# A change to a kernel

A Trainium2 kernel in Tile. Each change is traced through the code before it is run; then its result is given, and at the end why.

## The inputs

From the reference program:

~~~python
D_MODEL = 1024
BATCH = 1
SEQ = 512
DEPTH = 1
CHUNK = 64
N_META = 16
HEAD_DIM = 64
D_RW = D_MODEL // 2
H_RW = D_RW // HEAD_DIM
D_FX = D_MODEL // 2
H_FX = D_FX // HEAD_DIM
LORA_W = 64
LORA_A = 64
LORA_G = 128
D_FF = 4 * D_MODEL
QBLK = 128
C_RW = 3 * D_RW + LORA_W + LORA_A + LORA_G
C_FX = 3 * D_FX + H_FX
C_GATE = 2 * D_MODEL
C_IN = C_RW + C_FX + C_GATE
NORM_EPS = 1e-6
GN_EPS = 64e-5
DECAY_OFFSET = 0.5
kernel_name = "rwkv7_fox_gated_hybrid_trunk"
_drawn_inputs = setup_inputs
def setup_inputs(seed: int = 0) -> dict:
    key = jax.random.key(seed)
    ks = jax.random.split(key, 26)
    nrm = lambda k, shape, s: jax.random.normal(k, shape, jnp.float32) * s
    L = DEPTH
    return {
        "x": nrm(ks[0], (BATCH, SEQ, D_MODEL), 1.0),
        "meta": nrm(ks[1], (N_META, D_MODEL), 1.0),
        "norm_mix": 1.0 + nrm(ks[2], (L, D_MODEL), 0.02),
        "w_in": nrm(ks[3], (L, D_MODEL, C_IN), D_MODEL ** -0.5),
        "b_gate": nrm(ks[4], (L, C_GATE), 0.1),
        "b_f": 1.0 + nrm(ks[5], (L, H_FX), 0.5),
        "tm_mu": jax.random.uniform(ks[6], (L, C_RW), jnp.float32),
        "w0": jax.random.uniform(ks[7], (L, D_RW), jnp.float32, -4.0, 1.0),
        "w_lora_up": nrm(ks[8], (L, LORA_W, D_RW), LORA_W ** -0.5),
        "a0": nrm(ks[9], (L, D_RW), 0.1),
        "a_lora_up": nrm(ks[10], (L, LORA_A, D_RW), LORA_A ** -0.5),
        "g_lora_up": nrm(ks[11], (L, LORA_G, D_RW), LORA_G ** -0.5),
        "k_k": 0.85 + nrm(ks[12], (L, D_RW), 0.05),
        "k_a": 1.0 + nrm(ks[13], (L, D_RW), 0.05),
        "r_k": nrm(ks[14], (L, H_RW, HEAD_DIM), 0.1),
        "lnx_g": 1.0 + nrm(ks[15], (L, D_RW), 0.02),
        "lnx_b": nrm(ks[16], (L, D_RW), 0.02),
        "q_gain": 1.0 + nrm(ks[17], (L, HEAD_DIM), 0.02),
        "k_gain": 1.0 + nrm(ks[18], (L, HEAD_DIM), 0.02),
        "w_out_rw": nrm(ks[19], (L, D_RW, D_MODEL), D_RW ** -0.5),
        "w_out_fx": nrm(ks[20], (L, D_FX, D_MODEL), D_FX ** -0.5),
        "w_o": nrm(ks[21], (L, D_MODEL, D_MODEL), D_MODEL ** -0.5),
        "norm_mlp": 1.0 + nrm(ks[22], (L, D_MODEL), 0.02),
        "w_up": nrm(ks[23], (L, D_MODEL, D_FF), D_MODEL ** -0.5),
        "w_down": nrm(ks[24], (L, D_FF, D_MODEL), D_FF ** -0.5),
    }
def setup_inputs(seed=0):
    import zlib
    import numpy as np
    out = dict(_drawn_inputs(seed))
    spreads = {}
    factors = {'norm_mix': 3.954,
     'b_gate': 3.612,
     'a0': 4.921,
     'k_k': 64.0,
     'k_a': 3.592,
     'lnx_g': 186.686,
     'lnx_b': 196.254,
     'q_gain': 38.164,
     'k_gain': 38.022,
     'norm_mlp': 12.945}
    for name, (base, spread) in spreads.items():
        noise = np.random.default_rng([zlib.crc32(name.encode()), seed]).standard_normal(out[name].shape)
        drawn = base * np.exp(spread * noise) if base else spread * noise
        out[name] = __import__('jax').numpy.asarray(drawn.astype(out[name].dtype))
    for name, factor in factors.items():
        out[name] = (out[name] * factor).astype(out[name].dtype)
    return out
~~~

## The kernel

This version passes the check below.

~~~python
import math
from contextlib import ExitStack
import concourse.bass as bass
import concourse.tile as tile
from concourse import mybir
from concourse._compat import with_exitstack
F32 = mybir.dt.float32
F32R = mybir.dt.float32r
BF16 = mybir.dt.bfloat16
I32 = mybir.dt.int32
AF = mybir.ActivationFunctionType
ALU = mybir.AluOpType
AX = mybir.AxisListType
PSUM = bass.MemoryType.PSUM
DRAM = bass.MemoryType.DRAM
T = 528
NM = 16
S = 512
TP = 576
PADT = TP - T
NCH = 9
NBG = 16
HOLD = ["inv0"]*8+["inv1"]*8
GB = 2
HT = T // 2
KB = 8
CDEC = math.exp(-0.5)
C_MU = 0
C_W0 = 14
C_A0 = 18
C_KK = 22
C_KA = 26
C_RK = 30
C_LG = 34
C_LB = 38
C_QG = 42
C_KG = 43
C_BG = 44
C_BF = 60
C_GN = 61
N_PAR = 69
B_LORA = 0
B_GD = 1
B_FL = 2
B_PAIR = 3
B_GATE = 3 + 24
def bc(ap, dim, n):
    shape = list(ap.shape)
    shape.insert(dim, n)
    return ap.unsqueeze(dim).to_broadcast(shape)
@with_exitstack
def kernel_body(ctx, tc, ht, x, win, par, cst, gain, lora, wout, wo, wup, wdn, out, dbg=None):
    nc = tc.nc
    dbg = dbg or {}
    mm = nc.tensor.matmul
    act = nc.scalar.activation
    V, G, A = nc.vector, nc.gpsimd, nc.scalar
    def dump(name, ap):
        if name in dbg:
            nc.sync.dma_start(dbg[name], ap)
    cp = ctx.enter_context(tc.tile_pool(name="cp", bufs=1))
    wp = ctx.enter_context(tc.tile_pool(name="wp", bufs=2))
    dr = ctx.enter_context(tc.tile_pool(name="dr", bufs=1, space=DRAM))
    xs = []
    cs = cp.tile([128, 4, 128], F32, name="cs")
    pr = cp.tile([128, N_PAR], F32, name="pr")
    ident, ones_blk, tmask, cmask = (cs[:, i, :] for i in range(4))
    pr1 = cp.tile([128, 14], F32, name="pr1")
    prh = cp.tile([128, 4, 4], F32, name="prh")
    qg8 = cp.tile([128, 1], F32, name="qg8")
    eps = cp.tile([128, 1], F32, name="eps")
    smask = cp.tile([128, NCH, 64], BF16, name="smask")
    def rsqrt(x, pool, tag, shape, iters=3):
        y = pool.tile(shape, F32, name=tag + "y", tag=tag + "y")
        w = pool.tile(shape, F32, name=tag + "w", tag=tag + "w")
        V.tensor_scalar(y.bitcast(I32), x.bitcast(I32), -0.5, float(0x5F3759DF), ALU.mult, ALU.add)
        c = 1.0
        for _ in range(iters):
            V.tensor_tensor(w, x, y, ALU.mult)
            V.tensor_tensor(w, w, y, ALU.mult)
            V.scalar_tensor_tensor(y, w, 3.0 * c * c, y, ALU.subtract, ALU.mult)
            c = -2.0 * c ** 3
        V.tensor_scalar(y, y, 1.0 / c, None, ALU.mult)
        return y
    def load_h(src, low, tag, bufs, behind=None):
        raw = wp.tile([128, 512], F32, name=tag + "raw", bufs=bufs[0])
        nc.sync.dma_start(raw, src)
        hi = wp.tile([128, 512], F32R, name=tag + "hi", bufs=bufs[1])
        lo = wp.tile([128, 512], F32R, name=tag + "lo", bufs=bufs[2])
        c = A.copy(hi, raw)
        if behind is not None:
            after(c, behind)
        low.tensor_tensor(lo, raw, hi.bitcast(F32), ALU.subtract)
        return hi, lo
    def load_w(src, low=V):
        return [load_h(src[:, 512 * j:512 * j + 512], low, "w", (3, 3, 3)) for j in range(2)]
    def wk(w, k):
        return [x[:, 128 * (k % 4):128 * (k % 4) + 128] for x in w[k // 4]]
    def after(ins, prev):
        tc.add_manual_dep(ins.ins, prev.ins.name, mybir.DependencyInfo(mybir.DependencyClass.NoSync, mybir.DependencyReason.DATA),
                          reason="one accumulation at a time")
    def pinned(prev):
        p = nc.scalar.preload_act_table_set("natural_log_exp_and_others")
        after(p, prev)
        return p
    def split(hi, lo, x):
        A.copy(hi, x)
        V.tensor_tensor(lo, x, hi.bitcast(F32), ALU.subtract)
    def passes(w, x):
        return ((w[0], x[0]), (w[0], x[1]), (w[1], x[0]))
    yp = ctx.enter_context(tc.tile_pool(name="yp", bufs=1))
    y_rw = yp.tile([128, 4, S], F32, name="y_rw")
    y_fx = yp.tile([128, 4, S], F32, name="y_fx")
    gates_d = [dr.tile([128, S], F32, name=f"gd{i}") for i in range(16)]
    with ExitStack() as st:
        up = st.enter_context(tc.tile_pool(name="up", bufs=1))
        ps = st.enter_context(tc.tile_pool(name="ps", bufs=2, space=PSUM))
        def ppj(name="ppj"):
            return ps.tile([128, 512], F32, name=name, tag="pj", bufs=2)
        def pat(name="pat"):
            return ps.tile([128, 512], F32, name=name, tag="at", bufs=2)
        def psm(name="psm"):
            return ps.tile([128, 512], F32, name=name, tag="sm", bufs=3)
        def pbg(name="pbg"):
            return ps.tile([128, 512], F32, name=name, tag="bg", bufs=1)
        uhi = up.tile([128, KB, T], F32R, name="uhi")
        ulo = up.tile([128, KB, T], F32R, name="ulo")
        U = (uhi, ulo)
        V.memset(eps, 1e-6)
        nc.scalar.preload_act_table_set("natural_log_exp_and_others")
        with tc.tile_pool(name="xp", bufs=2) as xp:
            ones = xp.tile([128, 128], F32, name="ones", bufs=1)
            V.memset(ones, 1.0)
            xt = xp.tile([128, 2, KB, HT], F32, name="xt", bufs=1)
            for t in range(2):
                for c in range(4):
                    nc.sync.dma_start(xt[:, t, 2 * c:2 * c + 2, :].rearrange("p a b -> p (a b)"), ht[t, c])
                if t == 0:
                    nc.sync.dma_start(pr, par)
                    w_first = load_w(win[B_FL], G)
            nc.sync.dma_start(cs.rearrange("p a b -> p (a b)"), cst)
            rss = []
            for t in range(2):
                pq = psm("pss")[:, :HT]
                for c in range(4):
                    sq = xp.tile([128, 2, HT], F32, name="sq", bufs=3)
                    act(sq, xt[:, t, 2 * c:2 * c + 2, :], AF.Square)
                    if c == 0:
                        acc = xp.tile([128, HT], F32, name="acc")
                        V.tensor_tensor(acc, sq[:, 0, :], sq[:, 1, :], ALU.add)
                    else:
                        for k in range(2):
                            V.tensor_tensor(acc, acc, sq[:, k, :], ALU.add)
                mm(pq, ones, acc, start=True, stop=True)
                rs = xp.tile([128, HT], F32, name="rs")
                act(rs, pq, AF.Ln, bias=eps, scale=1.0 / 1024)
                act(rs, rs, AF.Exp, scale=-0.5)
                rss.append(rs)
            for t in range(2):
                tk = slice(HT * t, HT * t + HT)
                for c in range(4):
                    for k in range(2 * c, 2 * c + 2):
                        V.scalar_tensor_tensor(xt[:, t, k, :], xt[:, t, k, :], pr[:, C_GN + k:C_GN + k + 1], rss[t], ALU.mult, ALU.mult)
                    kk = slice(2 * c, 2 * c + 2)
                    A.copy(uhi[:, kk, tk], xt[:, t, kk, :])
                    (V, G)[c % 2].tensor_tensor(ulo[:, kk, tk], xt[:, t, kk, :], uhi[:, kk, tk].bitcast(F32), ALU.subtract)
        V.tensor_scalar(pr1, pr[:, C_MU:C_MU + 14], -1.0, 1.0, ALU.mult, ALU.add)
        V.tensor_scalar(prh[:, 0, :], pr[:, C_W0:C_W0 + 4], 0.5, None, ALU.mult)
        V.tensor_scalar(prh[:, 1, :], pr[:, C_A0:C_A0 + 4], 0.5, None, ALU.mult)
        V.tensor_scalar(prh[:, 2, :], pr[:, C_KA:C_KA + 4], 0.5, None, ALU.mult)
        V.tensor_scalar(prh[:, 3, :], pr[:, C_KA:C_KA + 4], -0.5, 1.0, ALU.mult, ALU.add)
        V.tensor_scalar(qg8, pr[:, C_QG:C_QG + 1], 0.125, None, ALU.mult)
        G.memset(smask, 1.0)
        G.memset(smask[:, :, 0:1], 0.0)
        def proj(blk, evac, parts=((0, HT), (HT, T)), w=None):
            w = w or load_w(win[blk], G)
            for a0, a1 in parts:
                po = ppj("pj")[:, :a1 - a0]
                n = 0
                for k in range(KB):
                    for a, b in passes(wk(w, k), U):
                        mm(po, a, b[:, k, a0:a1], start=n == 0, stop=n == 23)
                        n += 1
                evac(po, slice(a0, a1))
        SEQ = ((NM, T),)
        rp = st.enter_context(tc.tile_pool(name="rp", bufs=1))
        def tshift(blk, dst):
            tm = rp.tile([128, 1 + T], F32, name="tm")
            V.memset(tm[:, 0:1], 0.0)
            def evac(po, sl):
                act(tm[:, sl.start + 1:sl.stop + 1], po, AF.Copy, scale=pr[:, C_MU + blk:C_MU + blk + 1])
                V.scalar_tensor_tensor(dst[:, sl], po, pr1[:, blk:blk + 1], tm[:, sl], ALU.mult, ALU.add)
            return evac
        fF = rp.tile([8, T], F32, name="fF", tag="lc")
        fF_d = dr.tile([8, T], F32, name="fF_d")
        f0 = rp.tile([8, T], F32, name="f0", tag="tha")
        f1 = rp.tile([8, T], F32, name="f1", tag="sq")
        proj(B_FL, lambda po, sl: act(f0[:, sl], po[:8], AF.Identity, bias=pr[:8, C_BF:C_BF + 1]), w=w_first)
        V.scalar_tensor_tensor(f1, f0, -1.0, f0, ALU.mult, ALU.max)
        act(f1, f1, AF.Exp, scale=-1.0)
        act(f1, f1, AF.Ln, bias=1.0)
        V.scalar_tensor_tensor(f1, f0, 0.0, f1, ALU.min, ALU.subtract)
        V.memset(f0, 1.0)
        V.tensor_tensor_scan(fF, f0, f1, 0.0, ALU.mult, ALU.add)
        nc.sync.dma_start(fF_d, fF)
        dump("F", fF)
        lhi = cp.tile([128, 2, T], F32R, name="lhi")
        llo = cp.tile([128, 2, T], F32R, name="llo")
        for blk in (B_LORA, B_GD):
            lf = rp.tile([128, TP], F32, name="lf", tag="okk")
            proj(blk, tshift(12 + blk, lf))
            if blk == B_LORA:
                act(lf[:64, :T], lf[:64, :T], AF.Tanh)
            else:
                act(lf[:, :T], lf[:, :T], AF.Tanh, scale=0.5)
                V.tensor_scalar(lf[:, :T], lf[:, :T], 0.5, 0.5, ALU.mult, ALU.add)
            split(lhi[:, blk, :], llo[:, blk, :], lf[:, :T])
        fp = st.enter_context(tc.tile_pool(name="fp", bufs=1))
        Tt = rp.tile([128, 2, NCH, 64], F32, name="Tt")
        G.memset(Tt, 0.0)
        def fox_features(p):
            def normed(blk, parts, gcol, name, aug, off):
                f = fp.tile([128, T], F32, name="ff", tag="ff")
                sq = fp.tile([128, T], F32, name="fsq", tag="fsq")
                def evac(po, sl):
                    s_ = act(sq[:, sl], po, AF.Square)
                    V.tensor_copy(f[:, sl], po)
                    pq = pat("pssq")[:, :sl.stop - sl.start]
                    mm(pq, ones_blk, sq[:, sl], start=True, stop=True)
                    pin = pinned(s_)
                    after(act(sq[:, sl], pq, AF.Ln, bias=eps, scale=1.0 / 64), pin)
                proj(blk, evac, parts)
                c0 = parts[0][0]
                act(sq[:, c0:], sq[:, c0:], AF.Exp, scale=-0.5)
                tiles = []
                for e in range(2):
                    hs = slice(64 * e, 64 * e + 64)
                    t = fp.tile([66, T - c0], F32, name=f"{name}{e}")
                    V.scalar_tensor_tensor(t[:64, :], f[hs, c0:], gcol[hs], sq[hs, c0:], ALU.mult, ALU.mult)
                    G.memset(t[64:66, :], off)
                    nc.sync.dma_start(t[aug:aug + 1, :], fF_d[2 * p + e:2 * p + e + 1, c0:])
                    tiles.append(t)
                return tiles
            b0 = B_PAIR + 6 * p
            q = normed(b0, SEQ, qg8, "qa", 64, -1.0)
            k = normed(b0 + 1, ((0, HT), (HT, T)), pr[:, C_KG:C_KG + 1], "ka", 65, 1.0)
            vf = fp.tile([128, T], F32, name="vf", tag="ff")
            proj(b0 + 2, lambda po, sl: A.copy(vf[:, sl], po))
            vt = fp.tile([128, 4, 128], F32, name="vt")
            vm = fp.tile([16, 128], F32, name="vm")
            pv = pat("pv")
            for j in range(4):
                nc.tensor.transpose(pv[:, 128 * j:128 * j + 128], vf[:, NM + 128 * j:NM + 128 * j + 128], ident)
            A.copy(vt.rearrange("p a b -> p (a b)"), pv)
            pvm = pat("pvm")
            nc.tensor.transpose(pvm[:16, :128], vf[:, :NM], ident)
            A.copy(vm, pvm[:16, :128])
            return q, k, vt, vm
        def attention(p, q, k, vt, vm):
            for i in range(4):
                n = NM + 128 * (i + 1)
                for e in range(2):
                    parts = [(0, n)] if n <= 512 else [(0, n - 256), (n - 256, n)]
                    scs, nms = [], []
                    for a, b in parts:
                        sc = pat("psc")[:, :b - a]
                        mm(sc, q[e][:, 128 * i:128 * i + 128], k[e][:, a:b], start=True, stop=True)
                        if b == n:
                            V.tensor_tensor(sc[:, b - a - 128:], sc[:, b - a - 128:], cmask, ALU.add)
                        nm = fp.tile([128, 1], F32, name="nm", bufs=4)
                        V.tensor_reduce(nm, sc, AX.X, ALU.max, negate=True)
                        scs.append(sc)
                        nms.append(nm)
                    if len(parts) == 2:
                        V.tensor_tensor(nms[0], nms[0], nms[1], ALU.min)
                    pe = fp.tile([128, T], F32, name="pe", bufs=2)
                    rsum = fp.tile([128, 2], F32, name="rsum", bufs=3)
                    for x, (a, b) in enumerate(parts):
                        act(pe[:, a:b], scs[x], AF.Exp, bias=nms[0], accum_out=rsum[:, x:x + 1])
                    if len(parts) == 2:
                        V.tensor_tensor(rsum[:, 0:1], rsum[:, 0:1], rsum[:, 1:2], ALU.add)
                    V.reciprocal(rsum[:, 0:1], rsum[:, 0:1])
                    V.tensor_scalar(pe[:, :n], pe[:, :n], rsum[:, 0:1], None, ALU.mult)
                    pt = pat("ppt")
                    ptm = pt[:16, 384:] if i < 3 else pat("ppm")[:16, :128]
                    nc.tensor.transpose(ptm, pe[:, :NM], ident)
                    for j in range(i + 1):
                        nc.tensor.transpose(pt[:, 128 * j:128 * j + 128], pe[:, NM + 128 * j:NM + 128 * j + 128], ident)
                    pT = fp.tile([128, 5, 128], F32, name="pT")
                    V.tensor_copy(pT[:, :i + 1, :].rearrange("p a b -> p (a b)"), pt[:, :128 * (i + 1)])
                    A.copy(pT[:16, 4, :], ptm)
                    hs = slice(64 * e, 64 * e + 64)
                    py = pat("py")
                    mm(py[hs, :128], vm[:, hs], pT[:16, 4, :], start=True, stop=False)
                    for j in range(i + 1):
                        mm(py[hs, :128], vt[:, j, hs], pT[:, j, :], start=False, stop=j == i)
                    A.copy(y_fx[hs, p, 128 * i:128 * i + 128], py[hs, :128])
        def v9(t):
            return t.rearrange("p (a b) -> p a b", b=64)
        def rw_prepare(g, pend):
            st_ = [Pair(2 * g + j, pend) for j in range(2)]
            for q in st_:
                q.decay()
                q.proj_k()
                q.proj_r()
                q.keys()
                q.proj_v()
                q.rows()
                q.scores()
            return [(q.L, q.Bm, q.bkT, q.ov, q.bv, q.lw) for q in st_]
        def pad(t):
            G.memset(t[:, :PADT], 0.0)
            return t[:, PADT:]
        class Pair:
            def __init__(self, p, pend):
                self.p, self.pend, self.b0 = p, pend, B_PAIR + 6 * p + 3
            def col(self, base):
                return pr[:, base + self.p:base + self.p + 1]
            def decay(self):
                p = self.p
                lw = [wp.tile([128, 2, 128], F32R, name=f"lw{i}", bufs=2) for i in range(2)]
                lraw = wp.tile([128, 512], F32, name="wraw", bufs=3)[:, :256]
                nc.sync.dma_start(lraw, lora[p])
                split(lw[0].rearrange("p a c -> p (a c)"), lw[1].rearrange("p a c -> p (a c)"), lraw)
                self.lw = lw
                def lora_up(rows, dst, bias):
                    for a0, a1 in ((0, HT), (HT, T)):
                        po = ppj("pup")[:, :HT]
                        for n, (a, b) in enumerate(passes([x[rows, 0, :] for x in lw], [x[rows, 0, a0:a1] for x in (lhi, llo)])):
                            mm(po, a, b, start=n == 0, stop=n == 2)
                        act(dst[:, a0:a1], po, AF.Tanh, bias=bias, scale=0.5)
                self.sg = sg = rp.tile([128, TP], F32, name="sg")
                sgr = pad(sg)
                lora_up(slice(0, 64), sgr, prh[:, 0, p:p + 1])
                self.tha = rp.tile([128, TP], F32, name="tha")
                lora_up(slice(64, 128), pad(self.tha), prh[:, 1, p:p + 1])
                V.tensor_scalar(sgr, sgr, 0.5, 0.5, ALU.mult, ALU.add)
                self.lc = lc = rp.tile([128, TP], F32, name="lc")
                V.tensor_tensor_scan(lc, smask.rearrange("p a b -> p (a b)"), sg, 0.0, ALU.mult, ALU.add)
                self.P = P = rp.tile([128, NCH, 64], F32, name="P")
                act(P.rearrange("p a b -> p (a b)"), lc, AF.Exp, scale=-CDEC)
                act(lc, lc, AF.Exp, scale=CDEC)
                V.tensor_copy(self.pend[:, p % 2, :], P[:, :, 63])
            def proj_k(self):
                self.okk = rp.tile([128, TP], F32, name="okk")
                proj(self.b0, tshift(3 * self.p, pad(self.okk)))
            def proj_r(self):
                self.orr = rp.tile([128, TP], F32, name="orr")
                proj(self.b0 + 1, tshift(3 * self.p + 1, pad(self.orr)))
            def proj_v(self):
                self.ov = rp.tile([128, TP], F32, name="ov", bufs=2)
                proj(self.b0 + 2, tshift(3 * self.p + 2, pad(self.ov)))
            def keys(self):
                p = self.p
                okr, thr, kp, pinv = self.okk[:, PADT:], self.tha[:, PADT:], self.sg, v9(self.lc)
                self.sq = sq = rp.tile([128, TP], F32, name="sq")
                s_ = act(sq[:, :T], okr, AF.Square, scale=self.col(C_KK))
                for hc in (slice(0, HT), slice(HT, T)):
                    pq = ppj("pkk")[:, :HT]
                    mm(pq, ones_blk, sq[:, hc], start=True, stop=True)
                    V.tensor_scalar(sq[:, hc], pq, 1e-24, None, ALU.max)
                pin = pinned(s_)
                after(act(sq[:, :T], sq[:, :T], AF.Ln), pin)
                act(sq[:, :T], sq[:, :T], AF.Exp, scale=-0.5)
                V.tensor_scalar(kp[:, PADT:], thr, prh[:, 2, p:p + 1], prh[:, 3, p:p + 1], ALU.mult, ALU.add)
                V.tensor_tensor(kp[:, PADT:], kp[:, PADT:], okr, ALU.mult)
                V.scalar_tensor_tensor(okr, okr, self.col(C_KK), sq[:, :T], ALU.mult, ALU.mult)
                kkn, kp3, tha3 = v9(self.okk), v9(kp), v9(self.tha)
                self.BK = BK = rp.tile([128, NCH, 3, 64], F32, name="BK", tag="BK")
                V.scalar_tensor_tensor(BK[:, :, 2, :], kkn, 0.5, pinv, ALU.mult, ALU.mult)
                V.scalar_tensor_tensor(BK[:, :, 0, :], tha3, 1.0, BK[:, :, 2, :], ALU.add, ALU.mult)
                A.copy(BK[:, :, 2, :], BK[:, :, 0, :])
                G.tensor_tensor(BK[:, :, 1, :], kp3, pinv, ALU.mult)
            def rows(self):
                kkn, r3, P, kp, sq = v9(self.okk), v9(self.orr), self.P, self.sg, self.sq
                self.L = []
                for e in range(2):
                    hs = slice(64 * e, 64 * e + 64)
                    l1 = rp.tile([128, NCH, 128], F32, name=f"L{e}", bufs=2)
                    V.scalar_tensor_tensor(l1[hs, :, 1:64], kkn[hs, :, 1:64], -1.0, P[hs, :, 0:63], ALU.mult, ALU.mult)
                    V.tensor_scalar(l1[hs, :, 0:1], kkn[hs, :, 0:1], -1.0, None, ALU.mult)
                    V.tensor_tensor(l1[hs, :, 64:128], r3[hs], P[hs], ALU.mult)
                    self.L.append(l1)
                G.tensor_tensor(sq[:, :S], self.orr[:, 64:], kp[:, 64:], ALU.mult)
                rkb = rp.tile([128, 128], F32, name="rkb")
                V.tensor_scalar(rkb, ones_blk, self.col(C_RK), None, ALU.mult)
                bp = ppj("pbn")
                mm(bp, rkb, sq[:, :S], start=True, stop=True)
                self.bv = bv = rp.tile([128, S], F32, name="bv", bufs=2)
                V.tensor_tensor(bv, bp, self.ov[:, 64:], ALU.mult)
                act(bv, bv, AF.Identity, bias=self.col(C_LB))
            def scores(self):
                BK, L = self.BK, self.L
                self.Bm = Bm = rp.tile([128, NCH, 128], F32, name="Bm", bufs=2)
                for c0 in range(0, NCH, 3):
                    for e in range(2):
                        hs, os = slice(64 * e, 64 * e + 64), slice(64 - 64 * e, 128 - 64 * e)
                        sp = psm("psr").rearrange("p (a b) -> p a b", b=128)
                        for j in range(3):
                            mm(sp[:, j, :], BK[hs, c0 + j, e:e + 2, :].rearrange("p a b -> p (a b)"), L[e][hs, c0 + j, :], start=True, stop=True)
                        V.tensor_tensor(Bm[hs, c0:c0 + 3, :], sp[hs, :3, :], bc(tmask[hs], 1, 3), ALU.mult)
                        V.tensor_tensor(L[e][os, c0:c0 + 3, :], sp[os, :3, :], bc(tmask[os], 1, 3), ALU.mult)
                self.bkT = bkT = rp.tile([128, 2, NCH, 64], F32, name="bkT", bufs=2)
                for c0, c1 in ((0, 3), (3, 6), (6, 9)):
                    part = BK[:, c0:c1].rearrange("p a b c -> p a (b c)")
                    G.tensor_tensor(part, part, self.P[:, c0:c1, 63:64].to_broadcast([128, c1 - c0, 192]), ALU.mult)
                    for e in range(2):
                        hs = slice(64 * e, 64 * e + 64)
                        pb = v9(psm("pbt"))
                        for c in range(c0, c1):
                            nc.tensor.transpose(pb[:, c - c0, :], BK[hs, c, e:e + 2, :].rearrange("p a b -> p (a b)"), ident[hs, hs])
                        A.copy(bkT[:, e, c0:c1, :], pb[:, :c1 - c0, :])
        def rw_inverse(Bms):
            n2 = 2 * NCH
            Ain = rp.tile([128, 32, 32], F32, name="Ain", tag="Ain")
            G.memset(Ain, 0.0)
            for qd in range(4):
                rs_ = slice(32 * qd, 32 * qd + 32)
                o = 32 * (qd % 2)
                for pr_ in range(2):
                    m_ = A.copy(Ain[rs_, :, NCH * pr_:NCH * pr_ + NCH].rearrange("p t n -> p n t"), Bms[pr_][rs_, :, o:o + 32])
            marks[f"inv{len(marks)}"] = m_
            AX_ = rp.tile([128, 2, 32, 32], F32, name="AX", tag="BK")
            At, X = AX_[:, 0], AX_[:, 1]
            V.transpose(At, Ain)
            G.memset(X, 0.0)
            G.memset(X.rearrange("p a b -> p (a b)")[:, 0:1024:33], 1.0)
            tmp = rp.tile([128, 256], F32, name="tmp", tag="yT")
            for s in range(31):
                m, w = 31 - s, s + 1
                t3 = tmp[:, :m * w].rearrange("p (a b) -> p a b", b=w)
                V.tensor_tensor(t3, At[:, s + 1:, s:s + 1].to_broadcast([128, m, w]), bc(X[:, s, :w], 1, m), ALU.mult)
                V.tensor_tensor(X[:, s + 1:, :w], X[:, s + 1:, :w], t3, ALU.add)
            Tn = At
            V.transpose(Tn, X.rearrange("p t j -> p j t"))
            TT = rp.tile([128, 32, 32], F32, name="TT", tag="Ain")
            V.transpose(TT, X)
            Tt2 = Tt.rearrange("p a b c -> p (a b) c")
            for qd in range(4):
                rs_ = slice(32 * qd, 32 * qd + 32)
                o = 32 * (qd % 2)
                A.copy(Tt2[rs_, :, o:o + 32], TT[rs_, :, :n2].rearrange("p t n -> p n t"))
            W = rp.tile([128, n2, 32], F32, name="W", tag="orr")
            for pr_ in range(2):
                pw = psm("pw")[:, :NCH * 32].rearrange("p (a b) -> p a b", b=32)
                for c in range(NCH):
                    for e in range(2):
                        r0, r1 = slice(64 * e, 64 * e + 32), slice(64 * e + 32, 64 * e + 64)
                        mm(pw[r1, c, :], Bms[pr_][r0, c, 32:64], Tn[r0, :, NCH * pr_ + c], start=True, stop=True)
                for e in range(2):
                    r1 = slice(64 * e + 32, 64 * e + 64)
                    A.copy(W[r1, NCH * pr_:NCH * pr_ + NCH], pw[r1])
            for pr_ in range(2):
                pw2 = psm("pw2")[:, :NCH * 32].rearrange("p (a b) -> p a b", b=32)
                for c in range(NCH):
                    for e in range(2):
                        r0, r1 = slice(64 * e, 64 * e + 32), slice(64 * e + 32, 64 * e + 64)
                        mm(pw2[r0, c, :], W[r1, NCH * pr_ + c, :], TT[r1, :, NCH * pr_ + c], start=True, stop=True)
                for e in range(2):
                    r0 = slice(64 * e, 64 * e + 32)
                    A.copy(Tt[r0, pr_, :, 32:64], pw2[r0])
        def rw_chain(g, pend, prs):
            y = y_rw[:, 2 * g:2 * g + 2, :].rearrange("p a (b c) -> p a b c", c=64)
            def new_uv(c):
                uv = rp.tile([128, 2, 2, 2, 64], F32, name="uv", bufs=2)
                pv = psm("pvt").rearrange("p (a b) -> p a b", b=128)
                for pr_ in range(2):
                    nc.tensor.transpose(pv[:64, pr_, :], prs[pr_][3][:, 64 * c:64 * c + 64], ident)
                for e in range(2):
                    os = slice(64 - 64 * e, 128 - 64 * e)
                    A.copy(uv[os, :, e, :, :], bc(pv[:64, :2, 64 * e:64 * e + 64], 1, 2))
                return uv
            uv = new_uv(0)
            for e in range(2):
                V.memset(uv[64 * e:64 * e + 64, 1, e, :, :], 0.0)
            hss = [slice(0, 64), slice(64, 128)]
            for c in range(NCH):
                ch = psm("pch")[:, :384].rearrange("p (a b c) -> p a b c", b=2, c=64)
                for pr_ in range(2):
                    for e, hs in enumerate(hss):
                        mm(ch[hs, 0, pr_, :], prs[pr_][0][e][:, c, :64], uv[:, 1, e, pr_, :], start=True, stop=True)
                Rs = rp.tile([128, 2, 64], F32, name="Rs", bufs=2)
                V.tensor_copy(Rs, ch[:, 0])
                for pr_ in range(2):
                    for hs in hss:
                        mm(ch[hs, 1, pr_, :], Tt[hs, pr_, c, :], Rs[hs, pr_], start=True, stop=True)
                for e, hs in enumerate(hss):
                    V.tensor_copy(uv[hs, 0, e], ch[hs, 1])
                if c < NCH - 1:
                    nxt = new_uv(c + 1)
                    for pr_ in range(2):
                        for e, hs in enumerate(hss):
                            mm(ch[hs, 2, pr_, :], prs[pr_][2][:, e, c, :], uv[:, 0, e, pr_, :], start=True, stop=True)
                    SP = rp.tile([128, 2, 64], F32, name="SP", bufs=2)
                    for e, hs in enumerate(hss):
                        G.tensor_tensor(SP[hs], uv[hs, 1, e], pend[hs, :, c:c + 1].to_broadcast([64, 2, 64]), ALU.mult)
                    for e, hs in enumerate(hss):
                        V.tensor_tensor(nxt[hs, 1, e], ch[hs, 2], SP[hs], ALU.add)
                if c > 0:
                    py = v9(psm("pyy"))
                    last = [None, None]
                    for pr_ in range(2):
                        for e, hs in enumerate(hss):
                            m1 = mm(py[hs, pr_, :], prs[pr_][0][e][:, c, 64:128], uv[:, 1, e, pr_, :], start=True, stop=False)
                            if last[e] is not None:
                                after(m1, last[e])
                            last[e] = mm(py[hs, pr_, :], prs[pr_][1][hs, c, 64:128], uv[hs, 0, e, pr_, :], start=False, stop=True)
                    A.copy(y[:, :, c - 1, :], py[:, :2, :])
                if c in (4, 8):
                    group_norm(g, y[:, :, c - 4:c, :], c - 4, prs)
                if c < NCH - 1:
                    uv = nxt
        def group_norm(g, y, c0, prs):
            st1 = rp.tile([128, 2, 4], F32, name="st1")
            V.tensor_reduce(st1, y, AX.X, ALU.add)
            V.tensor_scalar(st1, st1, 1.0 / 64, None, ALU.mult)
            V.tensor_tensor(y, y, bc(st1, 3, 64), ALU.subtract)
            ysq = rp.tile([128, 2, 4, 64], F32, name="ysq", tag="tha")
            act(ysq, y, AF.Square)
            st2 = rp.tile([128, 2, 4], F32, name="st2")
            V.tensor_reduce(st2, ysq, AX.X, ALU.add)
            V.tensor_scalar(st2, st2, 1.0 / 64, 64e-5, ALU.mult, ALU.add)
            rs = rsqrt(st2, rp, "rsg", [128, 2, 4])
            V.tensor_tensor(y, y, bc(rs, 3, 64), ALU.mult)
            for pr_ in range(2):
                p = 2 * g + pr_
                yT = rp.tile([128, 4, 64], F32, name="yT", bufs=1)
                pt = ppj("pyt").rearrange("p (a b) -> p a b", b=128)
                for i in range(4):
                    nc.tensor.transpose(pt[:64, i, :], y[:, pr_, i, :], ident)
                for e in range(2):
                    A.copy(yT[64 * e:64 * e + 64], pt[:64, :, 64 * e:64 * e + 64])
                yf = yT.rearrange("p a b -> p (a b)")
                V.scalar_tensor_tensor(yf, yf, pr[:, C_LG + p:C_LG + p + 1], prs[pr_][4][:, 64 * c0:64 * c0 + 256], ALU.mult, ALU.add)
                po = ppj("pg")[:, :256]
                lw = prs[pr_][5]
                for n, (a, b) in enumerate(passes([x[:, 1, :] for x in lw], [x[:, 1, NM + 64 * c0:NM + 64 * c0 + 256] for x in (lhi, llo)])):
                    mm(po, a, b, start=n == 0, stop=n == 2)
                V.tensor_tensor(y_rw[:, p, 64 * c0:64 * c0 + 256], yf, po, ALU.mult)
        def gates():
            for i in range(16):
                po = pbg("pg") if i < NBG or i % 3 == 0 else ppj("pg")
                n = 0
                for kh in range(2):
                    w = load_h(win[B_GATE + i][:, 512 * kh:512 * kh + 512], G, "g", (2, 2, 2), marks.get(HOLD[i]))
                    for k in range(4):
                        for a, b in passes([x[:, 128 * k:128 * k + 128] for x in w], U):
                            mm(po, a, b[:, 4 * kh + k, NM:], start=n == 0, stop=n == 23)
                            n += 1
                gt = wp.tile([128, S], F32, name="gt", bufs=1)
                act(gt, po, AF.Identity, bias=pr[:, C_BG + i:C_BG + i + 1])
                nc.sync.dma_start(gates_d[i], gt)
        marks = {}
        for g in range(2):
            pend = rp.tile([128, 2, NCH], F32, name="pend")
            prs = rw_prepare(g, pend)
            rw_inverse([x[1] for x in prs])
            ff = fox_features(2 * g)
            rw_chain(g, pend, prs)
            attention(2 * g, *ff)
            ff = fox_features(2 * g + 1)
            attention(2 * g + 1, *ff)
        gates()
        dump("y_rw", y_rw.rearrange("p a b -> p (a b)"))
        dump("y_fx", y_fx.rearrange("p a b -> p (a b)"))
    hp = ctx.enter_context(tc.tile_pool(name="hp", bufs=1))
    hres = hp.tile([128, 4, 1024], F32, name="hres")
    yhi = hp.tile([128, KB, S], F32R, name="yhi", tag="zhi")
    ylo = hp.tile([128, KB, S], F32R, name="ylo", tag="zlo")
    ps = ctx.enter_context(tc.tile_pool(name="ps2", bufs=4, space=PSUM))
    def ppo():
        return ps.tile([128, 512], F32, name="po")
    def ppd():
        return ps.tile([128, 512], F32, name="pd")
    with ExitStack() as st:
        mp = st.enter_context(tc.tile_pool(name="mp", bufs=1))
        for j, src in enumerate((y_rw, y_fx)):
            for k in range(4):
                split(yhi[:, 4 * j + k, :], ylo[:, 4 * j + k, :], src[:, k, :])
        mhi = mp.tile([128, KB, S], F32R, name="mhi")
        mlo = mp.tile([128, KB, S], F32R, name="mlo")
        for m in range(KB):
            w = load_w(wout[m])
            pp = []
            for br in range(2):
                g = mp.tile([128, S], F32, name=f"gl{br}", bufs=2)
                nc.sync.dma_start(g, gates_d[8 * br + m])
                act(g, g, AF.Tanh, scale=0.5)
                po = ppo()
                n = 0
                for k in range(4 * br, 4 * br + 4):
                    for a, b in passes(wk(w, k), (yhi, ylo)):
                        mm(po, a, b[:, k, :], start=n == 0, stop=n == 11)
                        n += 1
                V.scalar_tensor_tensor(g, g, 1.0, po, ALU.add, ALU.mult)
                pp.append(g)
            G.tensor_tensor(pp[0], pp[0], pp[1], ALU.add)
            merged = act(mhi[:, m, :], pp[0], AF.Copy, scale=0.5)
            V.scalar_tensor_tensor(mlo[:, m, :], pp[0], 0.5, mhi[:, m, :].bitcast(F32), ALU.mult, ALU.subtract)
        M = (mhi, mlo)
        wohi = mp.tile([128, KB, 512], F32R, name="wohi")
        wolo = mp.tile([128, KB, 512], F32R, name="wolo")
        gB = mp.tile([128, 1024], F32, name="gB2")
        nc.sync.dma_start(gB, gain.to_broadcast([128, 1024]))
        for i in range(4):
            nc.sync.dma_start(hres[:, i, :], x[128 * i:128 * i + 128, :])
        zhi = hp.tile([128, KB, S], F32R, name="zhi", tag="zhi")
        zlo = hp.tile([128, KB, S], F32R, name="zlo", tag="zlo")
        pin = pinned(merged)
        early = []
        for j in range(2):
            we = yp.tile([128, 2, 2, 512], F32R, name=f"we{j}", tag=("y_rw", "y_fx")[j])
            for x in range(2):
                raw = wp.tile([128, 512], F32, name="wraw", bufs=3)
                nc.sync.dma_start(raw, wup[j][:, 512 * x:512 * x + 512])
                split(we[:, x, 0, :], we[:, x, 1, :], raw)
            early.append([(we[:, x, 0, :], we[:, x, 1, :]) for x in range(2)])
        pd = [ppo() for i in range(4)]
        for b2 in range(4):
            w = load_w(wo[0, b2])
            for i, b1 in [(i, b1) for b1 in range(2) for i in range(4)] if b2 < 3 else [(i, b1) for i in range(4) for b1 in range(2)]:
                k = 2 * b2 + b1
                for n, (a, b) in enumerate(passes(M, w[b1])):
                    mm(pd[i], a[:, k, 128 * i:128 * i + 128], b, start=k == 0 and n == 0, stop=k == 7 and n == 2)
        for k in range(KB):
            raw = wp.tile([128, 512], F32, name="wraw", bufs=3)
            nc.sync.dma_start(raw, wo[1, k // 2][:, 512 * (k % 2):512 * (k % 2) + 512])
            split(wohi[:, k, :], wolo[:, k, :], raw)
        ssb = mp.tile([128, 4], F32, name="ssb")
        for i in range(4):
            hr = hres[:, i, :512]
            V.tensor_tensor(hr, hr, pd[i], ALU.add)
            xt = mp.tile([128, 1024], F32, name="xt2", bufs=2)
            act(xt[:, :512], hr, AF.Square, accum_out=ssb[:, i:i + 1])
            V.tensor_scalar(ssb[:, i:i + 1], ssb[:, i:i + 1], 1.0 / 1024, 1e-6, ALU.mult, ALU.add)
        for i in range(4):
            po = ppo()
            n = 0
            for k in range(KB):
                for a, b in passes(M, (wohi, wolo)):
                    mm(po, a[:, k, 128 * i:128 * i + 128], b[:, k, :], start=n == 0, stop=n == 23)
                    n += 1
            hr = hres[:, i, :]
            V.tensor_tensor(hr[:, 512:], hr[:, 512:], po, ALU.add)
            xt = mp.tile([128, 1024], F32, name="xt2", bufs=2)
            ss = mp.tile([128, 1], F32, name="ss2", bufs=2)
            act(xt[:, 512:], hr[:, 512:], AF.Square, accum_out=ss)
            a_ = act(ss, ss, AF.Ln, bias=ssb[:, i:i + 1], scale=1.0 / 1024)
            after(a_, pin)
            act(ss, ss, AF.Exp, scale=-0.5)
            tk = slice(128 * i, 128 * i + 128)
            for j in range(2):
                cols, kk = slice(512 * j, 512 * j + 512), slice(4 * j, 4 * j + 4)
                V.scalar_tensor_tensor(xt[:, cols], hr[:, cols], ss, gB[:, cols], ALU.mult, ALU.mult)
                pt = ppd().rearrange("p (b c) -> p b c", c=128)
                for k in range(4):
                    nc.tensor.transpose(pt[:, k, :], xt[:, 512 * j + 128 * k:512 * j + 128 * k + 128], ident)
                A.copy(zhi[:, kk, tk], pt)
                V.tensor_tensor(zlo[:, kk, tk], pt, zhi[:, kk, tk].bitcast(F32), ALU.subtract)
        dump("hres", hres.rearrange("p a b -> p (a b)"))
    Z = (zhi, zlo)
    with ExitStack() as st:
        dp = st.enter_context(tc.tile_pool(name="dp", bufs=1))
        for hh in range(2):
            fhi = dp.tile([128, 16, S], F32R, name="fhi")
            flo = dp.tile([128, 16, S], F32R, name="flo")
            F = (fhi, flo)
            def up_part(w, po, t0, t1):
                n = 0
                for k in range(KB):
                    for a, b in passes(wk(w, k), Z):
                        mm(po[:, t0:t1], a, b[:, k, t0:t1], start=n == 0, stop=n == 23)
                        n += 1
            def up_evac(b_, po):
                r = dp.tile([128, 512], F32, name="r", bufs=2)
                act(r, po, AF.Relu)
                s2 = dp.tile([128, 512], F32, name="s2", bufs=2)
                V.scalar_tensor_tensor(s2, po, 0.0, r, ALU.max, ALU.mult)
                A.copy(fhi[:, b_, :], s2)
                V.tensor_tensor(flo[:, b_, :], s2, fhi[:, b_, :].bitcast(F32), ALU.subtract)
            first = 0
            if hh == 0:
                ws, pos = early + [load_w(wup[2])], [ppo() for i in range(3)]
                for w, po in zip(ws, pos):
                    up_part(w, po, 0, 256)
                for b_ in range(3):
                    up_part(ws[b_], pos[b_], 256, 512)
                    up_evac(b_, pos[b_])
                first = 3
            for b_ in range(first, 16):
                w = load_w(wup[16 * hh + b_])
                po = ppo()
                up_part(w, po, 0, 512)
                up_evac(b_, po)
            for ch in range(2):
                pd = [ppd() for i in range(4)]
                for b2 in range(8):
                    w = load_w(wdn[hh, ch, b2])
                    for i, b1 in [(i, b1) for b1 in range(2) for i in range(4)] if b2 < 7 else [(i, b1) for i in range(4) for b1 in range(2)]:
                        b_ = 2 * b2 + b1
                        for n, (a, b) in enumerate(passes(F, w[b1])):
                            mm(pd[i], a[:, b_, 128 * i:128 * i + 128], b, start=b_ == 0 and n == 0, stop=b_ == 15 and n == 2)
                for i in range(4):
                    hr = hres[:, i, 512 * ch:512 * ch + 512]
                    V.tensor_tensor(hr, hr, pd[i], ALU.add)
                    if hh == 1:
                        nc.sync.dma_start(out[128 * i:128 * i + 128, 512 * ch:512 * ch + 512], hr)
def host_layout(x, meta, norm_mix, w_in, b_gate, b_f, tm_mu, w0, w_lora_up, a0, a_lora_up, g_lora_up, k_k, k_a, r_k,
                lnx_g, lnx_b, q_gain, k_gain, w_out_rw, w_out_fx, w_o, norm_mlp, w_up, w_down):
    import numpy as np
    def blocks(w):
        n = w.shape[1] // 128
        return w.reshape(8, 128, n, 128).transpose(2, 1, 0, 3).reshape(n, 128, 1024)
    w = w_in[0]
    rw, fx, gt = w[:, :1792], w[:, 1792:1792 + 1544], w[:, 1792 + 1544:]
    fl = np.zeros((1024, 128), w.dtype)
    fl[:, :8] = fx[:, 1536:]
    cols = [rw[:, 1536:], fl]
    for p in range(4):
        s = slice(128 * p, 128 * p + 128)
        cols += [fx[:, 512 * j:512 * j + 512][:, s] for j in (0, 1, 2)]
        cols += [rw[:, 512 * j:512 * j + 512][:, s] for j in (1, 0, 2)]
    win = blocks(np.concatenate(cols + [gt], axis=1))
    mu = tm_mu[0]
    par = []
    for p in range(4):
        for j in (1, 0, 2):
            par.append(mu[512 * j + 128 * p:512 * j + 128 * p + 128])
    par += [mu[1536:1664], mu[1664:1792]]
    for v in (w0[0], a0[0], k_k[0], k_a[0], r_k[0].reshape(-1), lnx_g[0], lnx_b[0]):
        par += list(v.reshape(4, 128))
    par += [np.concatenate([q_gain[0]] * 2), np.concatenate([k_gain[0]] * 2)]
    par += list(b_gate[0].reshape(16, 128))
    bf = np.zeros(128, b_f.dtype)
    bf[:8] = b_f[0]
    par.append(bf)
    par += list(norm_mix[0].reshape(8, 128))
    i = np.arange(128)
    tm = np.concatenate([(i[:, None] % 64) < i[None, :64], (i[:, None] % 64) <= i[None, :64]], axis=1)
    cst = np.concatenate([np.eye(128), i[:, None] // 64 == i[None, :] // 64, tm,
                          np.where(i[None, :] > i[:, None], -1e30, 0.0)], axis=1).astype(np.float32)
    wo_ = np.concatenate([w_out_rw[0], w_out_fx[0]], axis=0)
    wd = w_down[0].reshape(2, 8, 2, 128, 2, 512).transpose(0, 4, 1, 3, 2, 5).reshape(2, 2, 8, 128, 1024)
    return {
        "ht": np.concatenate([meta, x[0]], axis=0).T.reshape(4, 2, 128, 2, HT).transpose(3, 0, 2, 1, 4).reshape(2, 4, 128, 2 * HT),
        "x": x[0],
        "win": win,
        "par": np.stack(par, axis=1),
        "cst": cst,
        "gain": norm_mlp,
        "lora": np.stack([np.concatenate([w_lora_up[0], a_lora_up[0]], axis=0), g_lora_up[0]], axis=1)
        .reshape(128, 2, 4, 128).transpose(2, 0, 1, 3).reshape(4, 128, 256),
        "wout": blocks(wo_),
        "wo": w_o[0].reshape(4, 2, 128, 2, 512).transpose(3, 0, 2, 1, 4).reshape(2, 4, 128, 1024),
        "wup": blocks(w_up[0]),
        "wdn": wd,
    }
def kernel(**inputs):
    import numpy as np
    import concourse.bacc as bacc
    from concourse.bass_utils import run_bass_kernel_spmd
    packed = host_layout(**{k: np.asarray(v) for k, v in inputs.items()})
    nc = bacc.Bacc("TRN2", target_bir_lowering=False, num_devices=1)
    arrays, args = {}, []
    for name, a in packed.items():
        a = np.ascontiguousarray(a)
        arrays[f"in_{name}"] = a
        args.append(nc.dram_tensor(f"in_{name}", a.shape, mybir.dt.from_np(a.dtype), kind="ExternalInput").ap())
    out = nc.dram_tensor("out_0", (S, 1024), F32, kind="ExternalOutput").ap()
    with tile.TileContext(nc) as tc:
        kernel_body(tc, *args, out)
    r = run_bass_kernel_spmd(nc, [arrays], core_ids=[0])
    return r.results[0]["out_0"].reshape(1, S, 1024)
~~~

## The check

Each version is built for the chip and then run in the instruction-level simulator with its race detector on. The run must end, and the outputs must be finite and agree with the reference within bounds. A version can fail by a data race, a semaphore race, a deadlock, NaN or inf, wrong values, a read of memory that it has not written, or a refusal by the build. The simulator fills memory that was never written with NaN and refuses most reads of bytes that still belong to an earlier tile. Tile gives a tile its slot at its first write; tiles of one tag take their slots in the order in which the code first writes them, while other ready work may be reordered; a deadlock over slots is found when the kernel is built.

## Change 1, to the kernel above

~~~diff
--- before.py
+++ after.py
@@ -22,6 +22,11 @@
 NBG = 16
 HOLD = ["inv0"]*8+["inv1"]*8
 GB = 2
+ATB = 2
+PTB = 1
+SMB = 2
+PIPE = 1
+MRG = 1
 HT = T // 2
 KB = 8
 CDEC = math.exp(-0.5)
@@ -118,9 +123,11 @@
         def ppj(name="ppj"):
             return ps.tile([128, 512], F32, name=name, tag="pj", bufs=2)
         def pat(name="pat"):
-            return ps.tile([128, 512], F32, name=name, tag="at", bufs=2)
+            return ps.tile([128, 512], F32, name=name, tag="at", bufs=ATB)
+        def ppt(name="ppt"):
+            return ps.tile([128, 512], F32, name=name, tag="pt", bufs=PTB) if PTB else pat(name)
         def psm(name="psm"):
-            return ps.tile([128, 512], F32, name=name, tag="sm", bufs=3)
+            return ps.tile([128, 512], F32, name=name, tag="sm", bufs=SMB)
         def pbg(name="pbg"):
             return ps.tile([128, 512], F32, name=name, tag="bg", bufs=1)
         uhi = up.tile([128, KB, T], F32R, name="uhi")
@@ -257,44 +264,54 @@
             A.copy(vm, pvm[:16, :128])
             return q, k, vt, vm
         def attention(p, q, k, vt, vm):
-            for i in range(4):
+            def scored(i, e):
                 n = NM + 128 * (i + 1)
-                for e in range(2):
-                    parts = [(0, n)] if n <= 512 else [(0, n - 256), (n - 256, n)]
-                    scs, nms = [], []
-                    for a, b in parts:
-                        sc = pat("psc")[:, :b - a]
-                        mm(sc, q[e][:, 128 * i:128 * i + 128], k[e][:, a:b], start=True, stop=True)
-                        if b == n:
-                            V.tensor_tensor(sc[:, b - a - 128:], sc[:, b - a - 128:], cmask, ALU.add)
-                        nm = fp.tile([128, 1], F32, name="nm", bufs=4)
-                        V.tensor_reduce(nm, sc, AX.X, ALU.max, negate=True)
-                        scs.append(sc)
-                        nms.append(nm)
-                    if len(parts) == 2:
-                        V.tensor_tensor(nms[0], nms[0], nms[1], ALU.min)
-                    pe = fp.tile([128, T], F32, name="pe", bufs=2)
-                    rsum = fp.tile([128, 2], F32, name="rsum", bufs=3)
-                    for x, (a, b) in enumerate(parts):
-                        act(pe[:, a:b], scs[x], AF.Exp, bias=nms[0], accum_out=rsum[:, x:x + 1])
-                    if len(parts) == 2:
-                        V.tensor_tensor(rsum[:, 0:1], rsum[:, 0:1], rsum[:, 1:2], ALU.add)
-                    V.reciprocal(rsum[:, 0:1], rsum[:, 0:1])
-                    V.tensor_scalar(pe[:, :n], pe[:, :n], rsum[:, 0:1], None, ALU.mult)
-                    pt = pat("ppt")
-                    ptm = pt[:16, 384:] if i < 3 else pat("ppm")[:16, :128]
-                    nc.tensor.transpose(ptm, pe[:, :NM], ident)
-                    for j in range(i + 1):
-                        nc.tensor.transpose(pt[:, 128 * j:128 * j + 128], pe[:, NM + 128 * j:NM + 128 * j + 128], ident)
-                    pT = fp.tile([128, 5, 128], F32, name="pT")
-                    V.tensor_copy(pT[:, :i + 1, :].rearrange("p a b -> p (a b)"), pt[:, :128 * (i + 1)])
-                    A.copy(pT[:16, 4, :], ptm)
-                    hs = slice(64 * e, 64 * e + 64)
-                    py = pat("py")
-                    mm(py[hs, :128], vm[:, hs], pT[:16, 4, :], start=True, stop=False)
-                    for j in range(i + 1):
-                        mm(py[hs, :128], vt[:, j, hs], pT[:, j, :], start=False, stop=j == i)
-                    A.copy(y_fx[hs, p, 128 * i:128 * i + 128], py[hs, :128])
+                parts = [(0, n)] if n <= 512 else [(0, n - 256), (n - 256, n)]
+                scs, nms = [], []
+                for a, b in parts:
+                    sc = pat("psc")[:, :b - a]
+                    mm(sc, q[e][:, 128 * i:128 * i + 128], k[e][:, a:b], start=True, stop=True)
+                    if b == n:
+                        V.tensor_tensor(sc[:, b - a - 128:], sc[:, b - a - 128:], cmask, ALU.add)
+                    nm = fp.tile([128, 1], F32, name="nm", bufs=4)
+                    V.tensor_reduce(nm, sc, AX.X, ALU.max, negate=True)
+                    scs.append(sc)
+                    nms.append(nm)
+                if len(parts) == 2:
+                    V.tensor_tensor(nms[0], nms[0], nms[1], ALU.min)
+                pe = fp.tile([128, T], F32, name="pe", bufs=2)
+                rsum = fp.tile([128, 2], F32, name="rsum", bufs=3)
+                for x, (a, b) in enumerate(parts):
+                    act(pe[:, a:b], scs[x], AF.Exp, bias=nms[0], accum_out=rsum[:, x:x + 1])
+                if len(parts) == 2:
+                    V.tensor_tensor(rsum[:, 0:1], rsum[:, 0:1], rsum[:, 1:2], ALU.add)
+                V.reciprocal(rsum[:, 0:1], rsum[:, 0:1])
+                V.tensor_scalar(pe[:, :n], pe[:, :n], rsum[:, 0:1], None, ALU.mult)
+                return pe
+            def mixed(i, e, pe):
+                pt = ppt("ppt")
+                pm = ppt("ppm") if i == 3 or not MRG else pt
+                ptm = pt[:16, 384:] if i < 3 else pm[:16, :128]
+                nc.tensor.transpose(ptm, pe[:, :NM], ident)
+                for j in range(i + 1):
+                    nc.tensor.transpose(pt[:, 128 * j:128 * j + 128], pe[:, NM + 128 * j:NM + 128 * j + 128], ident)
+                pT = fp.tile([128, 5, 128], F32, name="pT")
+                V.tensor_copy(pT[:, :i + 1, :].rearrange("p a b -> p (a b)"), pt[:, :128 * (i + 1)])
+                A.copy(pT[:16, 4, :], ptm)
+                hs = slice(64 * e, 64 * e + 64)
+                py = (pm[:, 128:256] if i == 3 else pm[:, 384:512]) if MRG else ppt("py")[:, :128]
+                mm(py[hs], vm[:, hs], pT[:16, 4, :], start=True, stop=False)
+                for j in range(i + 1):
+                    mm(py[hs], vt[:, j, hs], pT[:, j, :], start=False, stop=j == i)
+                A.copy(y_fx[hs, p, 128 * i:128 * i + 128], py[hs])
+            todo = [(i, e) for i in range(4) for e in range(2)]
+            ready = []
+            for i, e in todo:
+                ready.append((i, e, scored(i, e)))
+                if len(ready) > PIPE:
+                    mixed(*ready.pop(0))
+            for x in ready:
+                mixed(*x)
         def v9(t):
             return t.rearrange("p (a b) -> p a b", b=64)
         def rw_prepare(g, pend):
~~~

### Trace

1. The diff, in its order.
   - Constants: `ATB = 2`, `PTB = 1`, `SMB = 2`, `PIPE = 1`, `MRG = 1`.
   - `pat` keeps tag "at" with `bufs=ATB`. A new helper `ppt` makes [128, 512] fp32 tiles of tag "pt" with `bufs=PTB`. `psm` drops from 3 slots to `SMB`.
   - `attention` is cut into `scored(i, e)`, which returns `pe`, and `mixed(i, e, pe)`, which transposes `pe` and multiplies by V.
   - In `mixed`, `pt` and `pm` come from tag "pt", and `py` becomes a column range of `pm`.
   - A driver loop runs `scored` one item ahead of `mixed`.

2. PSUM space. Each [128, 512] fp32 tile takes 2 KiB per partition, one bank. The tags are pj 2, at 2, pt 1, sm 2, bg 1: 8 banks in all, and the Trainium skill's PSUM page gives 8 banks per partition. Before the change the sum was 2 + 2 + 3 + 1 = 8. The pools `ps2` open only after this one closes. Space closes exactly.

3. Does "sm" with two slots still let `rw_chain` move? In trip c = 0, `ch` is written first by `mm(ch[hs, 0, ...])` and takes slot 0. `new_uv(1)` writes `pvt` into slot 1, and its two `A.copy` reads free it without touching `ch`. `ch[hs, 2]` is then written and read into `nxt`, which frees slot 0. In trip c = 4, `pyy` comes after `ch` and `pvt`; `pvt` is freed by its copies into `nxt`, whose uv slot last held uv(3), read last by the `pyy` matmuls of trip 3. Those lie earlier. In trip c = 8 there is no `new_uv`, and `pyy` takes the free slot. At most two tiles are needed together, so no cycle forms here.

4. The other users of "sm": `pss`, `psr`, `pbt`, `pw` and `pw2` are each written by matmuls or transposes and read into SBUF before anything needs a later tile of that tag. One slot would do for each. Closed.

5. Tag "at" in `scored`. For i = 0, n = 144 and one `psc` exists. For i = 3, n = 528 and parts are (0, 272) and (272, 528): two `psc` tiles live until both `act(... AF.Exp ...)` reads, since `nms[0]` needs both maxima. Two slots hold two tiles. The mask add touches `sc[:, 128:256]` of the second part, within its 256 columns. The next `scored` waits for the Exp reads of this one, which need nothing from it. Closed.

6. SBUF tiles under the pipelining. The order is scored(0,0), scored(0,1), mixed(0,0), scored(1,0), mixed(0,1), and so on; the tail runs mixed(3,1). `pe` has two slots: the third `pe`, of scored(1,0), waits for the transposes of mixed(0,0), which are written before it. `nm` has 4 and `rsum` 3 slots, and their readers stay inside `scored`. `pT` has one slot, released by the `py` matmuls of the previous `mixed`. Every item is passed once, so every range of `y_fx` is still written. Nothing fails here.

7. `mixed` at i = 0. `pm = ppt("ppm") if i == 3 or not MRG else pt` gives `pm` = `pt`, one tile. `ptm` is `pt[:16, 384:]`; transposes fill `pt[:, 0:128]`; `pT` is copied out by V and A; then `py = pm[:, 384:512]` is overwritten by a matmul with `start=True`. Could that matmul destroy data not yet read? Its columns overlap `ptm`, but the matmul reads `pT[:16, 4, :]`, which `A.copy(pT[:16, 4, :], ptm)` produces. At i = 2 the transposes use columns 0 to 383, and the chain's later matmuls need `pT[:, j, :]`. The tile's dependency tracking orders the rest. The skill's PSUM page says `first_mm` clears bits, not data, so the columns already transposed survive. `py[hs]` for e = 1 lies on partitions 64 to 127, matching the output slice. Only the `y_fx` copy must finish before the next `ppt` tile is written, and it depends on nothing later. Sound for i = 0, 1, 2.

8. `mixed` at i = 3, e = 0. Now `pt = ppt("ppt")` and `pm = ppt("ppm")` are two different tiles of tag "pt", which has `PTB = 1` slot. `ptm = ... else pm[:16, :128]`. Which tile is written first?
   - `nc.tensor.transpose(ptm, pe[:, :NM], ident)` comes first, so `pm` takes the only slot.
   - `nc.tensor.transpose(pt[:, 128 * j:...], ...)` for j = 0 is the first write of `pt`, and it needs a slot of the same tag.

9. When is `pm` released? Its accessors are the transpose into `ptm`, the read `A.copy(pT[:16, 4, :], ptm)`, and, because `py = (pm[:, 128:256] if i == 3 else ...)`, also the five `py` matmuls and `A.copy(y_fx[hs, p, 384:512], py[hs])`. A release depends on all accessors. The matmuls `mm(py[hs], vt[:, j, hs], pT[:, j, :], ...)` read `pT[:, 0:4]`, which is written by `V.tensor_copy(pT[:, :i + 1, :]..., pt[:, :512])`. That copy reads `pt`.

10. Can any order break this? `pt` cannot be written until `pm` gives up the slot; `pm` cannot give it up until `py` has been computed and read; `py` needs `pT`, which needs `pt`. Reordering other ready work does not help, because first writes within one tag follow the code, and here `pm` precedes `pt`. Another tag's free bank cannot serve: `ppt` falls back to `pat` only if `PTB` is 0. The cycle closes on the first i = 3 trip, in attention(0), and no runtime value takes part in it.

11. Operand legality, briefly. The transposes write fp32 PSUM from fp32 SBUF, `py` stays inside one bank, and no GpSimd instruction touches PSUM. No refusal on rules appears. Numerics would not be reached.

12. Weighing. The reduced "sm" pool and the reuse of `pt` columns for `py` both close. The one-slot tag "pt" holding `pm` while `pt` must be filled is a certain circular wait on every schedule, and it is met while the slots are allocated at the build. The forecast is a deadlock over slots.

Verdict before the run: it deadlocks (chance of passing: 3 in 100).

### Result

The version deadlocked.

~~~text
DeadlockException: Deadlock detected!
Tile ppt_2108 (needed by I-2111, InstMatmult from kernel.py::297) is waiting for a slot of tag 'pt' of pool 'ps' (bufs=1); all of that tag's slots are held by ppm_2109.
Tile qa0_3469 (needed by I-3471, InstMemset from kernel.py::247) is waiting for a slot of tag 'qa0' (without tag= or offset=, a tile's tag is its name) of pool 'fp' (bufs=1); all of that tag's slots are held by qa0_2186.
Tile qa1_3473 (needed by I-3475, InstMemset from kernel.py::247) is waiting for a slot of tag 'qa1' (without tag= or offset=, a tile's tag is its name) of pool 'fp' (bufs=1); all of that tag's slots are held by qa1_2190.
Tile ka0_3554 (needed by I-3556, InstMemset from kernel.py::247) is waiting for a slot of tag 'ka0' (without tag= or offset=, a tile's tag is its name) of pool 'fp' (bufs=1); all of that tag's slots are held by ka0_2271.
Tile ka1_3558 (needed by I-3560, InstMemset from kernel.py::247) is waiting for a slot of tag 'ka1' (without tag= or offset=, a tile's tag is its name) of pool 'fp' (bufs=1); all of that tag's slots are held by ka1_2275.
Tile psc_2355 (needed by I-2356, InstMatmult from kernel.py::273) is waiting for a slot of tag 'at' of pool 'ps' (bufs=2); all of that tag's slots are held by pv_2346, pvm_2352.
Tile vm_2345 (needed by I-2354, InstTensorCopy from kernel.py::264) is waiting for a slot of tag 'vm' (without tag= or offset=, a tile's tag is its name) of pool 'fp' (bufs=1); all of that tag's slots are held by vm_1511.
Tile vt_2344 (needed by I-2351, InstTensorCopy from kernel.py::261) is waiting for a slot of tag 'vt' (without tag= or offset=, a tile's tag is its name) of pool 'fp' (bufs=1); all of that tag's slots are held by vt_1510.
Tile fsq_3478 (needed by I-3516, InstActivation from kernel.py::233) is waiting for a slot of tag 'fsq' (without tag= or offset=, a tile's tag is its name) of pool 'fp' (bufs=1); all of that tag's slots are held by fsq_3424.
[cut]
~~~

## Trying a fix

Steps 8 to 10 found it: `ppt_2108` (I-2111) waits for tag 'pt', `bufs=1`, whose slot `ppm_2109` holds. The other printed waits likely follow; the list is cut. The repair can give `pm` at i = 3 a slot elsewhere; tag "at" is free of `psc` by then.

~~~diff
--- before.py
+++ after.py
@@ -291,5 +291,5 @@
             def mixed(i, e, pe):
                 pt = ppt("ppt")
-                pm = ppt("ppm") if i == 3 or not MRG else pt
+                pm = pat("ppm") if i == 3 else pt
                 ptm = pt[:16, 384:] if i < 3 else pm[:16, :128]
                 nc.tensor.transpose(ptm, pe[:, :NM], ident)
~~~

Tag "pt" now carries one tile per `mixed`, released by the `pT` copy at i = 3. Tag "at" lends `ppm` a slot after the Exp reads of `scored`, and `ppm` needs no later "at" tile. PSUM stays at 8 banks. The risk left is a fault hidden behind the first: two "sm" slots in `rw_chain`, or `py` sharing a bank with the transposes. Both look ordered, so a pass is likely. Chance of passing: 88 in 100.

The patched version passed the check.

The pass confirms that the slot cycle is gone, that the bank sum holds and that two "sm" slots suffice here; the patched version was not run on a chip. It cures the fault. Given up is the separate tag for `ppm` and `py` at `i == 3`, which now share "at" with `psc`. The branch with `MRG = 0`, also rewritten, was not tested. Another repair, which was not tried, would use one tile at `i == 3` and write `ptm` into `pt` after the copy of `pt` to `pT`.

## Why change 1 failed

The deciding rule, that a tile takes its slot at its first write and that first writes of one tag follow the code, comes from the statement of the check; Tile gives a slot back only after all accessors of the tile, as step 9 uses. Before the change `ppt`, `ppm` and `py` came from `pat` with two slots, and `py` was a separate tile, so `A.copy(pT[:16, 4, :], ptm)` was the last use of `ppm`.

On a chip. The build stops while the instructions are being ordered, so no program exists and nothing reaches a chip.

The trace in hindsight. The forecast was right, and steps 8 to 10 decided it.

The remark of step 3 on trip 4 holds in the order of the code: `new_uv(5)` takes the slot of uv(3), which is also read for `SP`, and the `pyy` matmuls of trip 3 are the last reads of it that the code writes.

The bank sum 2 + 2 + 1 + 2 + 1 = 8 recounts. The passing run of the patched version, with the same `SMB = 2`, bears out steps 3 to 7 for that check.

To carry over. When tiles are merged or come to share a tag, list in order the first write and the last use of every tile of that tag, above all in the branch where more of them exist. Where a tile must wait because every slot is taken, check that at least one holder can reach its last use without the waiting tile; with one slot, that holder is the only one.
